# A change to a kernel

A Trainium2 kernel in raw Bass. Each change is traced through the code before it is run; then its result is given, and at the end why.

## The inputs

From the reference program:

~~~python
D_MODEL = 1024
BATCH = 1
SEQ = 256
DEPTH = 2
RET_HEADS = 4
RET_DK = 128
RET_DV = 128
FOX_HEADS = 8
FOX_DH = 64
D_FF = 2816
CHUNK = 128
Q_BLOCK = 128
ROPE_BASE = 10000.0
EPS = 1e-6
RET_QK = RET_HEADS * RET_DK
RET_V = RET_HEADS * RET_DV
FOX_W = FOX_HEADS * FOX_DH
IN_SPLITS = (RET_QK, RET_QK, RET_V, RET_V, FOX_W, FOX_W, FOX_W, FOX_HEADS, D_MODEL, D_MODEL)
IN_COLS = sum(IN_SPLITS)
GRID_W = 64
CTX_LEN = 256
HEAD_DIM = 64
A_Q_HEADS = 16
A_KV_HEADS = 4
A_GROUP = A_Q_HEADS // A_KV_HEADS
WINDOW = 128
BLOCK = 128
B_HEADS = D_MODEL // (2 * HEAD_DIM)
N_EXPERTS = 16
N_GROUPS = 4
GROUP_SIZE = N_EXPERTS // N_GROUPS
TOP_K = 2
GROUP_SCORE_K = 2
D_EXPERT = D_MODEL // 2
ROPE_THETA = 10000.0
N_A_LAYERS = (DEPTH + 1) // 2
N_B_LAYERS = DEPTH // 2
DEEPNORM_ALPHA = (2 * DEPTH) ** 0.25
DEEPNORM_BETA = (8 * DEPTH) ** -0.25
LN_EPS = 1e-6
SUBLN_EPS = 1e-5
NEG_INF = -1e30
ATTN_SCALE = HEAD_DIM ** -0.5
F32 = jnp.float32
_drawn_inputs = setup_inputs
def setup_inputs(seed=0):
    out = dict(first_inputs(seed))
    for name, value in second_inputs(seed + 1).items():
        if name != "x":
            out[name + "_2"] = value
    return out
def setup_inputs(seed=0):
    import zlib
    import numpy as np
    out = dict(_drawn_inputs(seed))
    spreads = {}
    factors = {'norm_ffn1': 3.225,
     'ret_norm': 16.758,
     'norm_ffn2': 3.668,
     'b_ada_2': 3.131,
     'sink_a_2': 56.348,
     'lambda_b_2': 6.026,
     'subln_b_2': 124.097,
     'b_forget': 3.361,
     'norm_final': 3.169}
    for name, (base, spread) in spreads.items():
        noise = np.random.default_rng([zlib.crc32(name.encode()), seed]).standard_normal(out[name].shape)
        drawn = base * np.exp(spread * noise) if base else spread * noise
        out[name] = __import__('jax').numpy.asarray(drawn.astype(out[name].dtype))
    for name, factor in factors.items():
        out[name] = (out[name] * factor).astype(out[name].dtype)
    return out
~~~

## The kernel

This version passes the check below. Parts that the changes do not touch are left out, as marked.

~~~python
from contextlib import ExitStack
import numpy as np
import concourse.bass as bass
from concourse import mybir
P = 128
D = 1024
FF = 2816
NE = 16
DE = 512
ALU = mybir.AluOpType
ACT = mybir.ActivationFunctionType
F32 = mybir.dt.float32
# ... lines 13 to 17 left out
ALPHA = 4.0 ** 0.25
# ... lines 19 to 60 left out
    def up(self, event=None, by=1):
        self.n += by
        if event is not None:
            self.also(event)
        return self.handle, by
    def also(self, event):
        assert event not in self.seen, event
        self.seen[event] = self.n
    def at(self, event):
        return self.handle, (1 if self.known is None else self.known[event])
    def last(self):
        return self.handle, self.n
# ... lines 73 to 75 left out
    def wait_ge(self, handle, value):
        if self.met.get(id(handle), 0) < value:
            self.met[id(handle)] = value
            self.e.wait_ge(handle, value)
class Banks:
    def __init__(self, ids):
        self.ids, self.i = ids, 0
    def take(self):
        self.i += 1
        return self.ids[(self.i - 1) % len(self.ids)]
NRAW = 4
SUB = 1024
NSPLIT = 5
# ... lines 89 to 95 left out
def build(nc, A, out, consts, decay, known):
    with ExitStack() as ctx:
# ... lines 98 to 108 left out
        XL = sb("XL", [P, 2, D])
        XC = sb("XC", [P, 2, D])
        HB = sb("HB", [P, 2, D])
        GB = sb("GB", [P, 2, D])
        SC = sb("SC", [P, 13700])
        CN = sb("CN", [P, sum(w for _, w in CONSTS)])
        SM = sb("SM", [P, 1340])
        CNT = sb("CNT", [P, 24], U32)
        IDX = sb("IDX", [P, 80], U32)
        ROW = sb("ROW", [P, 16], U32)
        MK = sb("MK", [P, 384], BF16)
        PS = [ctx.enter_context(nc.psum_tensor(f"PS{i}", [P, 512], F32)) for i in range(8)]
        HD = nc.dram_tensor("HD", [512, D], F32, kind="Internal").ap()
        MOD = nc.dram_tensor("MOD", [2, 2, 6144], F32, kind="Internal").ap()
        YD = nc.dram_tensor("YD", [NE * 512, D], F32, kind="Internal").ap()
# ... lines 124 to 126 left out
        first_in, const_in, ctx_in, fill_in, end_in, out_in = (count(n) for n in (
            "first_landed", "consts_landed", "ctx_landed", "fill_landed", "last_gains_landed", "out_landed"))
        bias_in, hid_in, fold_in, g1_in, g2_in = ([count(f"{n}{i}") for i in range(2)] for n in (
            "mod_bias_landed", "hidden_rows_landed", "fold_rows_landed", "attention_gate_landed", "expert_gate_landed"))
        x_in, mod_out, gain_in, hd_out, yd_out, yd_end, xg_in, yf_in, yg_in = ([count(f"{n}{i}") for i in range(2)] for n in (
            "x_landed", "mod_stored", "gain_landed", "hd_stored", "yd_stored", "yd_last_stored", "xg_landed",
            "first_results_landed", "second_results_landed"))
        more_pe, more_act, more_dve, more_gate, more_up, more_xg, more_yd = (count(f"more_{n}") for n in (
            "pe_done", "act_done", "dve_done", "gate_landed", "up_landed", "xg_landed", "yd_stored"))
        more_down = [count(f"more_down_landed{i}") for i in range(2)]
        C, at = {}, 0
# ... lines 138 to 140 left out
        ident = C["ident"]
# ... lines 142 to 149 left out
        stat = small(512)
# ... lines 151 to 173 left out
        def half_of(t, v):
            return t[:, 512 * v:512 * v + 512]
        bank = {}
        freed = [[] for _ in range(8)]
        chunks, parts, of = [], [], {}
# ... lines 179 to 181 left out
        def plan(name, w, k0, nk, c0, ncol, gain, whole=False):
# ... lines 183 to 248 left out
        def lo_parts(e, q, m, most=NSPLIT):
            for _ in range(min(most, until_low(m) - split_lo[0])):
                i = split_lo[0]
                j = splits[i]
                split_lo[0] += 1
                q.wait_ge(*hi_done.at(j))
                for c, g in chunk_cuts(j):
                    hi = HI[:, i % NSPLIT, c].bitcast(F32)
                    if g is None:
                        e.tensor_tensor(LO[:, i % NSPLIT, c], raw_of(j)[:, c], hi, ALU.subtract).then_inc(*lo_done.up())
                    else:
                        e.scalar_tensor_tensor(LO[:, i % NSPLIT, c], raw_of(j)[:, c], g, hi, ALU.mult,
                                               ALU.subtract).then_inc(*lo_done.up())
                lo_done.also(j)
# ... lines 263 to 290 left out
        def pe_free(q, b):
            for c, event in freed[b]:
                q.wait_ge(*c.at(event))
        def pe_gemm(e, q, name, w, k0, nk, c0, ncol, xh, xl, tiles, banks, first, last, gain=None):
# ... lines 295 to 314 left out
        def pe_proj(e, q, name, w, c0, ncol, xh, xl, tiles, banks, gain=None):
# ... lines 316 to 320 left out
        def pe_by_tile(e, q, name, w, c0, xh, xl, tiles, banks, ready, gain=None):
# ... lines 322 to 342 left out
        def pe_turn(e, q, name, srcs, rot):
            b = pe_bank(q, name, rot)
            pe_free(q, b)
            for k, s in enumerate(srcs):
                x = e.matmul(PS[b][:, k * P:k * P + P], s, ident, start=True, stop=True, is_transpose=True)
            x.then_inc(*pe.up(name))
            return b
        def pe_spin(e, q, n, rot):
            b = rot.take()
            pe_free(q, b)
            for _ in range(n):
                e.matmul(PS[b][:, 0:P], ident, ident, start=True, stop=True)
        def blocks(src, n=4, at=0):
            return [src[:, (at + k) * P:(at + k + 1) * P] for k in range(n)]
        def every(src, n, at=0):
# ... lines 358 to 376 left out
        def spread_rows(row):
            return row.partition_broadcast(P).rearrange("p a n -> p (a n)")
# ... lines 379 to 1263 left out
        def stream(g):
            return XL[:, g, :] if g < 2 else XC[:, g - 2, :]
        def mv(g, i):
            return stat[:, 16 * g + 12 + i:16 * g + 13 + i]
# ... lines 1268 to 1322 left out
        def dve_add_half(e, q, s, g, h, u, src, gate):
            xs = half_of(stream(g), h)
            e.tensor_tensor(u, src, half_of(gate, h), ALU.mult).then_inc(*dve.up(f"{s} gated {g}{h}"))
            q.wait_ge(*dve.last())
            e.scalar_tensor_tensor(xs, xs, ALPHA, u, ALU.mult, ALU.add).then_inc(*dve.up(f"{s} added {g}{h}"))
            q.wait_ge(*dve.last())
            e.bn_stats(stat[:, 16 * g + 6 * h:16 * g + 6 * h + 6], xs).then_inc(*dve.up())
        def dve_stats(e, q, s, g):
            q.wait_ge(*dve.last())
            e.bn_aggr(stat[:, 16 * g + 12:16 * g + 14], stat[:, 16 * g:16 * g + 12]).then_inc(*dve.up())
            q.wait_ge(*dve.last())
            e.tensor_scalar(mv(g, 1), mv(g, 1), 1.0, EPS, ALU.mult, ALU.add).then_inc(*dve.up(f"{s} var {g}"))
        def pool_stats(e, q, s, g):
            q.wait_ge(*dve.at(f"{s} var {g}"))
# ... lines 1337 to 1352 stand in the diff
            a, b = ta[:, 0:64 * nh], tb[:, 0:64 * nh]
# ... lines 1354 to 1369 left out
        HBS = [HB[:, 0, :], HB[:, 1, :]]
# ... lines 1371 to 1628 left out
        O_TILES = [(0, 1, 2, 3), (0, 1)]
# ... lines 1630 to 1688 left out
        def dve_hidden_lo(e, q, s, t):
            for h in range(2):
                dve_lo(e, q, f"{s} hT {t}{h}", tile(X4l, t)[:, 4 * h:4 * h + 4, :],
                       tile(X4h, t)[:, 4 * h:4 * h + 4, :])
# ... lines 1693 to 1716 left out
        x_t0, x_t1, x_gs, x_gsel = carve(256, 256, 16, 16, at=640, limit=2048)
        x_tmp = [x_t0, x_t1]
        x_g0, x_g1, x_y0, x_y1, x_f0, x_f1, x_f2, x_f3, x_s2 = carve(*[1024] * 8, 64, at=2048, limit=10628)
        x_g, x_y, x_fold = [x_g0, x_g1], [x_y0, x_y1], [(x_f0, x_f2), (SC[:, 10628:11652], SC[:, 11652:12676])]
# ... lines 1721 to 1726 stand in the diff
        x_T = [[FR[:, 2048 * i + 1024 * v:2048 * i + 1024 * v + 1024].rearrange("p (k t) -> p k t", k=8)
# ... lines 1728 to 1730 left out
        X_TILES = [4, 2]
        X_COLS, X_WIDE = [4, 3], [P, 64]
        def slots(l):
            return IDX[:, 64:64 + 2 * X_TILES[l]].rearrange("p (k t) -> p k t", k=2)
# ... lines 1735 to 1743 left out
        def dve_places(e, q, l):
# ... lines 1745 to 1754 left out
            row, col = (x.rearrange("p (k t) -> p k t", k=2) for x in (x_gs[:, 0:8], x_gsel[:, 0:8]))
            for i in range(2 * NT):
                e.tensor_scalar(x_row[i], C["iota"], row[:, i // NT, i % NT:i % NT + 1], None, ALU.is_equal).then_inc(*dve.up())
                e.tensor_scalar(x_tid[i][:, 0:w], C["iota"][:, 0:w], col[:, i // NT, i % NT:i % NT + 1],
                                C["tid"][:, i % NT:i % NT + 1], ALU.is_equal, ALU.mult).then_inc(*dve.up(f"{s} hot {i}"))
# ... lines 1760 to 1763 left out
        def more_raw(l, i):
            return RAW[:, (parts[edge[l] - 1][0] + 1 + i) % NRAW, :]
        def down_set(l, i):
# ... lines 1767 to 1776 stand in the diff
            key, col, step, top = x_y1[:, 0:n], x_y1[:, 64:72], x_y1[:, 72:88], x_y1[:, 96:104]
            same = x_y1[:, 512:512 + 8 * n].rearrange("p (i c) -> p i c", i=8)
# ... lines 1779 to 1781 left out
            e.tensor_scalar(key, C["iota"][:, 16:16 + n], -1.0, 64.0, ALU.mult, ALU.add).then_inc(*dve.up())
# ... lines 1783 to 1785 left out
# ... lines 1786 to 1791 stand in the diff
                e.tensor_scalar(CNT[:, 16:24], col, float(P), None, ALU.mult).then_inc(*dve.up())
            else:
                e.tensor_scalar(CNT[:, 16:24], col, 64.0, 1024.0, ALU.mult, ALU.add).then_inc(*dve.up())
            for j in (2, 3):
                e.tensor_scalar(step[:, 8 * j - 16:8 * j - 8], col, 16.0 * j, 16.0, ALU.is_ge, ALU.mult).then_inc(*dve.up())
            e.tensor_tensor(same, C["iota"][:, 16:16 + n].unsqueeze(1).to_broadcast([P, 8, n]),
                            col.unsqueeze(2).to_broadcast([P, 8, n]), ALU.is_equal).then_inc(*dve.up())
# ... lines 1799 to 1806 left out
        def further(e, q, l, mine, one, first=None, end=None, i=0):
# ... lines 1808 to 1822 left out
                        e.inc_swdge_sem([c.handle], [c.n - n], mode="add")
                    elif c.n > n:
                        e.sem_inc(c.handle, c.n - n)
# ... lines 1826 to 1841 stand in the diff
                    for k in range(8):
                        x = e.matmul(PS[2 + v][:, :], x_g[1][:, P * k:P * k + P],
                                     more_raw(l, 2 * v + k // 4)[:, 512 * (k % 4):512 * (k % 4) + 512], start=k == 0, stop=k == 7)
# ... lines 1845 to 1859 stand in the diff
                for v, landed in enumerate((more_gate, more_up)):
                    q.wait_ge(*landed.at(f"{s} w"))
                    for k in range(8):
                        for h in range(2):
                            c = 512 * (k % 4) + 256 * h
                            x = e.matmul(PS[2 + v][64 * h:64 * h + 64, 0:256], x_g[1][:, 64 * k:64 * k + 64],
                                         more_raw(l, 2 * v + k // 4)[:, c:c + 256], start=k == 0, stop=k == 7)
# ... lines 1867 to 1883 stand in the diff
            further(e, q, l, [more_pe], one, first)
            more_pe.also(f"m{l} all")
            q.wait_ge(*more_act.at(f"m{l} all"))
# ... lines 1887 to 1921 stand in the diff
                more_dve.also(f"{s} xT in")
                q.wait_ge(*more_pe.at(f"{s} ab 1"))
# ... lines 1924 to 1935 stand in the diff
                e.indirect_dma_start(out=x_g[0], out_offset=None, in_=HD[:, :],
                                     in_offset=bass.IndirectOffsetOnAxis(ap=IDX[:, 72 + i:73 + i], axis=0),
                                     bounds_check=511, oob_is_err=False).then_inc(*more_xg.up(f"{s} x", by=16))
# ... lines 1939 to 1941 left out
        def sp_further(e, q, l):
            n = parts[edge[l] - 1][0]
# ... lines 1944 to 1956 stand in the diff
                                *more_down[side_].up(by=16))
                    more_down[side_].also(f"{s} w")
                if l and i == 0:
# ... lines 1960 to 1966 stand in the diff
                        e.dma_start(more_raw(l, 2 * v + h).rearrange("p (k c) -> p k c", k=4),
                                    A[w][l, bass.ds(k, 1)].rearrange("e (p k) c -> p (e k) c", p=P)[
                                        :, 4 * h:4 * h + 4, :]).then_inc(*landed.up(by=16))
# ... lines 1970 to 2001 left out
        def pe_moe(e, q, l, rot):
# ... lines 2003 to 2067 left out
                freed[b] = [(dve, f"{s} pT {i} lo")]
# ... lines 2069 to 2074 stand in the diff
                    for name, w, user in (("a", "w_gate_2", act), ("b", "w_up_2", dve)):
# ... lines 2076 to 2081 stand in the diff
                    q.wait_ge(*dve.at(f"{s} pT {i - 1} lo"))
                    yb = [pe_bank(q, f"{s} y {i - 1}{h}", rot) for h in range(2)]
# ... lines 2084 to 2093 stand in the diff
                for g in range(2):
                    q.wait_ge(*xg_in[g].at(f"m0 x {14 + g}"))
                q.wait_ge(*more_xg.at("m0 all"))
# ... lines 2097 to 2128 left out
            for i in range(NE + 1):
# ... lines 2130 to 2135 stand in the diff
                if 0 < i < NE:
# ... lines 2137 to 2146 left out
                if i + 1 < NE:
# ... lines 2148 to 2172 stand in the diff
            q.wait_ge(*dve.at(f"{s} weights"))
            e.activation(ya, ya, ACT.Copy, scale=x_s2[:, 12 + t:13 + t]).then_inc(*act.up(f"{s} first {t}"))
        def act_add_second(e, q, t):
            yb = x_pair[t % 2][1]
            q.wait_ge(*yg_in[t % 2].at(f"m0 y {t}"))
            e.activation(yb, yb, ACT.Copy, scale=x_s2[:, 16 + t:17 + t]).then_inc(*act.up(f"m0 second {t}"))
        def pool_add_ctx(e, q, t):
            q.wait_ge(*act.at(f"m0 second {t}"))
            q.wait_ge(*g2_in[1].at("m0 gate 1"))
            for h in range(2):
                ya, yb = (half_of(y, h) for y in x_pair[t % 2])
# ... lines 2184 to 2186 left out
        def dve_add_ctx(e, q, t):
            for h in range(2):
                xs = half_of(stream(t), h)
                q.wait_ge(*pool.at(f"m0 gated {t}{h}"))
                e.scalar_tensor_tensor(xs, xs, ALPHA, half_of(x_pair[t % 2][0], h), ALU.mult, ALU.add).then_inc(
                    *dve.up(f"m0 added {t}{h}"))
# ... lines 2193 to 2220 stand in the diff
            big, eq = (x.rearrange("p (g i j) -> p g i j", i=4, j=4)[:, 0:n, :, :] for x in x_tmp)
# ... lines 2222 to 2305 left out
        def dve_weights(e, q, l):
# ... lines 2307 to 2319 left out
            if l == 1:
                for g in range(2):
# ... lines 2322 to 2337 stand in the diff
            e.tensor_scalar(none, PS[bank[f"{s} tokens"]][:, 0:NE], -0.5, BIG, ALU.is_ge, ALU.mult).then_inc(*dve.up())
            q.wait_ge(*dve.last())
            e.tensor_tensor(ROW[:, :], none, C["row"], ALU.add).then_inc(*dve.up(f"{s} rows"))
        def dve_moe(e, q, l):
# ... lines 2342 to 2358 left out
            for _ in dve_ada(e, q, s, X_FILL[l], x_stage):
# ... lines 2360 to 2365 stand in the diff
                    dve_fold_step(e, q, s, (i - 4) // 3, (i - 4) % 3, *x_fold[(i - 4) // 3], x_fold_t)
# ... lines 2367 to 2379 left out
                if i:
                    for k, m in enumerate(of[f"{s} y {i - 1}"]):
# ... lines 2382 to 2404 stand in the diff
            for t in range(NT):
# ... lines 2406 to 2422 left out
            if l == 1:
                for g in range(2):
                    q.wait_ge(*yf_in[g].at(f"m0 y {2 + g}"))
                    q.wait_ge(*yg_in[g].at(f"m0 y {2 + g}"))
            for i in range(NE - 2):
# ... lines 2428 to 2446 stand in the diff
        def sp_attn_gains(e, q, l, name):
            sp_gain(e, q, f"g {name}", A["ln_attn_g_2"][l:l + 1, :], 1)
            sp_gain(e, q, f"b {name}", A["ln_attn_b_2"][l:l + 1, :], 0)
        def sp_moe(e, q, l):
            s, NT = f"m{l}", X_TILES[l]
            for m in of[f"{s} router"]:
                load_chunks(e, q, m)
# ... lines 2454 to 2463 stand in the diff
                    for m in of[f"{s} a {i}"] + of[f"{s} b {i}"]:
# ... lines 2465 to 2467 left out
                        load_chunks(e, q, m)
# ... lines 2469 to 2474 stand in the diff
        b_turn = [b_p1, b_p0]
# ... lines 2476 to 2484 left out
        def pe_attn_b(e, q):
            s = "qb"
            rot, rot2 = Banks([0, 1, 2, 3]), Banks([4, 5, 6, 7])
# ... lines 2488 to 2492 left out
            for blk in range(6):
# ... lines 2494 to 2502 stand in the diff
                    q.wait_ge(*dve.at(f"{s} hT {t}1 lo"))
# ... lines 2504 to 2614 left out
        def dve_modulate_b(e, q, t):
            G, B = x_fold[0]
            q.wait_ge(*pool.at(f"m0 rstd {t}"))
            q.wait_ge(*dve.last())
            e.scalar_tensor_tensor(b_hid[t], stream(t), mv(t, 0), G, ALU.subtract, ALU.mult).then_inc(*dve.up())
            q.wait_ge(*dve.last())
            e.scalar_tensor_tensor(b_hid[t], b_hid[t], mv(t, 1), B, ALU.mult, ALU.add).then_inc(*dve.up(f"qb hid {t}"))
# ... lines 2622 to 2854 left out
~~~

## The check

Each version is built for the chip and then run in the instruction-level simulator with its race detector on. The run must end, and the outputs must be finite and agree with the reference within bounds. A version can fail by a data race, a semaphore race, a deadlock, NaN or inf, wrong values, a read of memory that it has not written, or a refusal by the build. The simulator fills memory that was never written with NaN and refuses most reads of bytes that still belong to an earlier tile. The race detector takes semaphore waits and drains, with what follows from them, as order. Queue order serves between TensorE's matmuls and transposes, except in the row-tile case below; on another engine it does not order a compute instruction's write after an earlier compute instruction's read, whatever the distance. It also counts as data races, when nothing orders them, two engines on one PSUM bank and 32-partition quadrant, reads included; two matmuls from different row tiles of one tiling mode into one bank and quadrant; and two Pool instructions in which different Q7 cores both read or both write the same 16 partitions, the cores being counted from each operand's start partition. A wait on an engine's compute instruction covers its earlier compute instructions. Most reads of SBUF or PSUM bytes last written under another tensor's name are refused, padding included.

## Change 1, to the kernel above

~~~diff
--- before.py
+++ after.py
@@ -1337,16 +1337,15 @@
             e.tensor_tensor(mv(g, 1), mv(g, 1), C["half"].to_broadcast([P, 1]), ALU.pow).then_inc(
                 *pool.up(f"{s} rstd {g}"))
         def dve_norms(e, q, s, gain, tiles):
-            row = XC if gain == "m1" else GB
             for g in tiles:
                 x = stream(g)
                 q.wait_ge(*pool.at(f"{s} rstd {g}"))
                 q.wait_ge(*(end_in.at("gains") if gain == "m1" else gain_in[1].at(f"g {gain}")))
-                e.scalar_tensor_tensor(x, x, mv(g, 0), row[:, 1, :], ALU.subtract, ALU.mult).then_inc(*dve.up())
+                e.scalar_tensor_tensor(x, x, mv(g, 0), GB[:, 1, :], ALU.subtract, ALU.mult).then_inc(*dve.up())
                 if gain != "m1":
                     q.wait_ge(*gain_in[0].at(f"b {gain}"))
                 q.wait_ge(*dve.last())
-                e.scalar_tensor_tensor(x, x, mv(g, 1), row[:, 0, :], ALU.mult, ALU.add).then_inc(
+                e.scalar_tensor_tensor(x, x, mv(g, 1), GB[:, 0, :], ALU.mult, ALU.add).then_inc(
                     *dve.up(f"{s} x {g}"))
         def dve_rope(e, q, src, nh, t, ta, tb, event):
             cos, sin = C["cos2"][:, 64 * t:64 * t + 64], C["sin2"][:, 64 * t:64 * t + 64]
@@ -1721,6 +1720,13 @@
         x_fold_t = SC[:, 12676:13700]
         x_s, x_p = ([half_of(f, b) for b in range(2)] for f in (x_f1, x_f3))
         x_pair = [(x_g0, x_g1), (x_y0, x_y1)]
+        x_early = [[(x_g0, x_g1), (x_fold_t, SC[:, 0:1024])], [(XC[:, 0, :], XC[:, 1, :]), (x_f0, x_f2)]]
+        x_gated = [[x_early[l][0][1], x_early[l][1][1]] for l in range(2)]
+        x_hot_T, x_hot_tmp, x_hot = SC[:, 512:1024], SC[:, 1184:1312], SC[:, 1536:2048]
+        x_ew, x_lw, x_lcol, x_mw = x_s2[:, 20:24], [x_s2[:, 24:28], x_s2[:, 28:32]], x_s2[:, 48:56], x_s2[:, 56:60]
+        LATE = (NE - 2, NE - 1)
+        def by_result(x):
+            return x.rearrange("p (k t) -> p k t", k=2)[:, :, 0:2]
         x_row = [x_y1[:, P * i:P * i + P] for i in range(8)]
         x_sel = x_f3[:, 512:592]
         x_tid = [x_f3[:, 64 * i:64 * i + 64] for i in range(8)]
@@ -1767,10 +1773,10 @@
             return i % 2 if l else 0
         def more_w(l, i):
             if l == 0:
-                return [SC[:, 0:1024], SC[:, 1024:2048], x_y1, x_fold_t]
+                return [more_raw(0, j)[:, 1024 * h:1024 * h + 1024] for j in range(2) for h in range(2)]
             if down_set(l, i):
-                return [SC[:, 0:1024], SC[:, 1024:2048], x_fold_t, GB[:, 0, :]]
-            return [x_f0, x_f2, *x_fold[1]]
+                return [*x_early[1][0], *x_early[1][1]]
+            return [SC[:, 0:1024], x_fold_t, *x_fold[1]]
         def dve_list(e, q, l):
             s, n, wide = f"m{l}", 16 * (X_COLS[l] - 1), X_WIDE[l]
             cf, tokens = x_s2[:, 32:48], PS[bank[f"{s} tokens"]][:, 16:16 + n]
@@ -1786,6 +1792,7 @@
             e.max(top, key).then_inc(*dve.up())
             q.wait_ge(*dve.last())
             e.tensor_scalar(col, top, -1.0, 64.0, ALU.mult, ALU.add).then_inc(*dve.up())
+            e.tensor_scalar(x_lcol, top, -1.0, 64.0, ALU.mult, ALU.add).then_inc(*dve.up())
             e.tensor_copy(CNT[:, 0:8], top).then_inc(*dve.up())
             q.wait_ge(*dve.last())
             if l == 0:
@@ -1826,16 +1833,35 @@
             q.met = met
         def pe_further(e, q, l):
             def first():
-                for b in range(8):
+                for b in range(4):
                     pe_free(q, b)
             def one(i, s, prev):
                 q.wait_ge(*more_xg.at(f"{s} x"))
+                if prev:
+                    q.wait_ge(*more_dve.at(f"{prev} gated"))
+                    if l == 0:
+                        q.wait_ge(*more_act.at(f"{prev} y in"))
                 for k, b in enumerate(every(x_g[0], 8) + every(x_g[0], 8, 4)):
                     x = e.matmul(PS[k // 4][:, P * (k % 4):P * (k % 4) + P], b, ident, start=True, stop=True,
                                  is_transpose=True)
                 x.then_inc(*more_pe.up(f"{s} xT"))
                 q.wait_ge(*more_dve.at(f"{s} xT in"))
                 (whole if l == 0 else strips)(i, s, prev)
+                q.wait_ge(*more_dve.at(f"{s} hot"))
+                for t in range(2):
+                    x = e.matmul(PS[3][:, P * t:P * t + P], x_hot[:, 256 + P * t:384 + P * t], ident, start=True, stop=True,
+                                 is_transpose=True)
+                x.then_inc(*more_pe.up(f"{s} hot T"))
+                q.wait_ge(*more_dve.at(f"{s} hot in"))
+                q.wait_ge(*more_dve.at(f"{s} gated"))
+                for t in range(2):
+                    for h in range(2):
+                        if l == 0:
+                            hot, y = x_hot[:, P * t:P * t + P], half_of(x_g[1], h)
+                        else:
+                            hot, y = x_hot[64 * h:64 * h + 64, P * t:P * t + P], x_y[0][64 * h:64 * h + 64, 0:512]
+                        x = e.matmul(PS[4 + 2 * t + h][:, :], hot, y, start=False, stop=False)
+                x.then_inc(*more_pe.up(f"{s} sum"))
             def whole(i, s, prev):
                 for v, landed in enumerate((more_gate, more_up)):
                     q.wait_ge(*landed.at(f"{s} w"))
@@ -1845,15 +1871,13 @@
                     x.then_inc(*more_pe.up(f"{s} ab {v}"))
                 q.wait_ge(*more_dve.at(f"{s} p"))
                 for k, b in enumerate(every(x_p[0], 4)):
-                    x = e.matmul(PS[4][:, P * k:P * k + P], b, ident, start=True, stop=True, is_transpose=True)
+                    x = e.matmul(PS[2][:, P * k:P * k + P], b, ident, start=True, stop=True, is_transpose=True)
                 x.then_inc(*more_pe.up(f"{s} pT"))
                 q.wait_ge(*more_dve.at(f"{s} pT in"))
                 q.wait_ge(*more_down[down_set(l, i)].at(f"{s} w"))
-                if prev:
-                    q.wait_ge(*more_act.at(f"{prev} y in"))
                 for h in range(2):
                     for k in range(4):
-                        x = e.matmul(PS[5 + h][:, :], x_p[1][:, P * k:P * k + P],
+                        x = e.matmul(PS[h][:, :], x_p[1][:, P * k:P * k + P],
                                      half_of(more_w(l, i)[k], h), start=k == 0, stop=k == 3)
                 x.then_inc(*more_pe.up(f"{s} y"))
             def strips(i, s, prev):
@@ -1867,17 +1891,15 @@
                     x.then_inc(*more_pe.up(f"{s} ab {v}"))
                 q.wait_ge(*more_dve.at(f"{s} p"))
                 for j in range(2):
-                    x = e.matmul(PS[4][:, P * j:P * j + P], x_p[0][:, P * j:P * j + P], ident, start=True, stop=True,
+                    x = e.matmul(PS[2][:, P * j:P * j + P], x_p[0][:, P * j:P * j + P], ident, start=True, stop=True,
                                  is_transpose=True)
                 x.then_inc(*more_pe.up(f"{s} pT"))
                 q.wait_ge(*more_dve.at(f"{s} pT in"))
                 q.wait_ge(*more_down[down_set(l, i)].at(f"{s} w"))
-                if prev:
-                    q.wait_ge(*more_act.at(f"{prev} y in"))
                 for k in range(4):
                     c = P * (k % 2) + 64 * (k // 2)
                     for h in range(2):
-                        x = e.matmul(PS[5][64 * h:64 * h + 64, :], x_p[1][:, c:c + 64], half_of(more_w(l, i)[k], h),
+                        x = e.matmul(PS[0][64 * h:64 * h + 64, :], x_p[1][:, c:c + 64], half_of(more_w(l, i)[k], h),
                                      start=k == 0, stop=k == 3)
                 x.then_inc(*more_pe.up(f"{s} y"))
             q.wait_ge(*dve.at(f"m{l} list"))
@@ -1887,35 +1909,55 @@
         def act_further(e, q, l):
             def first():
                 q.wait_ge(*dve.at(f"m{l} p 14"))
-                q.wait_ge(*yd_end[0].at(f"m{l} y 14"))
-                q.wait_ge(*fill_in.at("all"))
+                if l == 0:
+                    q.wait_ge(*yd_end[0].at(f"m{l} y 14"))
+                    q.wait_ge(*fill_in.at("all"))
+                    q.wait_ge(*dve.at("m0 gated 141"))
             def one(i, s, prev):
+                if prev and l == 0:
+                    q.wait_ge(*more_dve.at(f"{prev} gated"))
                 q.wait_ge(*more_pe.at(f"{s} ab 0"))
                 w = DE // (1 + l)
                 e.activation(x_s[0][:, 0:w], PS[2][:, 0:w], ACT.Silu).then_inc(*more_act.up(f"{s} silu"))
+                if l:
+                    return
                 q.wait_ge(*more_pe.at(f"{s} y"))
                 q.wait_ge(*more_yd.last())
-                for h in range(2 - l):
-                    e.activation(half_of(x_y[0], h), PS[5 + h][:, :], ACT.Copy).then_inc(*more_act.up())
+                for h in range(2):
+                    e.activation(half_of(x_y[0], h), PS[h][:, :], ACT.Copy).then_inc(*more_act.up())
                 more_act.also(f"{s} y in")
                 q.wait_ge(*more_act.last())
-                row = e.value_load(CNT[0:1, 16 + i:17 + i], min_val=NE * P, max_val=(X_TILES[l] * NE - 1) * P + 64 * l)
-                if l == 0:
-                    e.dma_start(YD[bass.ds(row, P), :], x_y[0]).then_inc(*more_yd.up(by=16))
-                else:
-                    for h in range(2):
-                        e.dma_start(YD[bass.ds(row, 64), 512 * h:512 * h + 512],
-                                    x_y[0][64 * h:64 * h + 64, 0:512]).then_inc(*more_yd.up(by=16))
+                row = e.value_load(CNT[0:1, 16 + i:17 + i], min_val=NE * P, max_val=(X_TILES[l] * NE - 1) * P)
+                e.dma_start(YD[bass.ds(row, P), :], x_y[0]).then_inc(*more_yd.up(by=16))
             q.wait_ge(*dve.at(f"m{l} list"))
-            further(e, q, l, [more_act, more_yd], one, first)
+            further(e, q, l, [more_act] if l else [more_act, more_yd], one, first)
             more_act.also(f"m{l} all")
             more_yd.also(f"m{l} all")
         def dve_further(e, q, l):
             def first():
                 q.wait_ge(*pe.at(f"m{l} done"))
+                q.wait_ge(*pe.at(f"m{l} late 11"))
+                if l:
+                    q.wait_ge(*yd_out[0].at("m1 y 12"))
             def one(i, s, prev):
+                w, wide = DE // (1 + l), X_WIDE[l]
+                if prev:
+                    q.wait_ge(*more_pe.at(f"{prev} sum"))
+                row, mine = by_result(x_gs[:, 0:8]), x_mw.rearrange("p (k t) -> p k t", k=2)
+                e.tensor_scalar(mine, by_result(x_gsel[:, 0:8]), x_lcol[:, i:i + 1], None, ALU.is_equal).then_inc(*more_dve.up())
+                q.wait_ge(*more_dve.last())
+                e.tensor_tensor(mine, mine, by_result(x_s2[:, 12:20]), ALU.mult).then_inc(*more_dve.up())
+                q.wait_ge(*more_dve.last())
+                slot = C["iota"][:, P - wide:P].unsqueeze(1).to_broadcast([P, P // wide, wide])
+                for t in range(2):
+                    hot, tmp = (x.rearrange("p (a c) -> p a c", c=wide) for x in (x_hot[:, 256 + P * t:384 + P * t], x_hot_tmp))
+                    e.tensor_scalar(hot, slot, row[:, 0, t:t + 1], mine[:, 0, t:t + 1], ALU.is_equal, ALU.mult).then_inc(*more_dve.up())
+                    e.tensor_scalar(tmp, slot, row[:, 1, t:t + 1], mine[:, 1, t:t + 1], ALU.is_equal, ALU.mult).then_inc(*more_dve.up())
+                    q.wait_ge(*more_dve.last())
+                    e.tensor_tensor(hot, hot, tmp, ALU.add).then_inc(*more_dve.up())
+                    q.wait_ge(*more_dve.last())
+                more_dve.also(f"{s} hot")
                 q.wait_ge(*more_pe.at(f"{s} xT"))
-                w, wide = DE // (1 + l), X_WIDE[l]
                 for h in range(2):
                     e.tensor_copy(x_g[1][:, 4 * wide * h:4 * wide * h + 4 * wide].rearrange("p (k t) -> p k t", k=4),
                                   PS[h][:, :].rearrange("p (k t) -> p k t", k=4)[:, :, P - wide:P]).then_inc(*more_dve.up())
@@ -1924,12 +1966,26 @@
                 q.wait_ge(*more_act.at(f"{s} silu"))
                 e.tensor_tensor(x_p[0][:, 0:w], x_s[0][:, 0:w], PS[3][:, 0:w], ALU.mult).then_inc(*more_dve.up(f"{s} p"))
                 q.wait_ge(*more_pe.at(f"{s} pT"))
-                e.tensor_copy(x_p[1][:, 0:w], PS[4][:, 0:w]).then_inc(*more_dve.up(f"{s} pT in"))
+                e.tensor_copy(x_p[1][:, 0:w], PS[2][:, 0:w]).then_inc(*more_dve.up(f"{s} pT in"))
+                q.wait_ge(*more_pe.at(f"{s} hot T"))
+                e.tensor_copy(x_hot[:, 0:256], PS[3][:, 0:256]).then_inc(*more_dve.up(f"{s} hot in"))
+                q.wait_ge(*more_pe.at(f"{s} y"))
+                for h in range(2):
+                    if l == 0:
+                        q.wait_ge(*more_act.at(f"{s} y in"))
+                        e.tensor_tensor(half_of(x_g[1], h), half_of(x_y[0], h), half_of(HBS[0], h), ALU.mult).then_inc(*more_dve.up())
+                    else:
+                        at_ = slice(64 * h, 64 * h + 64)
+                        e.tensor_tensor(x_y[0][at_, 0:512], PS[0][at_, :], HBS[0][at_, 512 * h:512 * h + 512], ALU.mult).then_inc(
+                            *more_dve.up())
+                more_dve.also(f"{s} gated")
             q.wait_ge(*dve.at(f"m{l} list"))
             further(e, q, l, [more_dve], one, first)
         def pool_further(e, q, l):
             def first():
                 q.wait_ge(*pe.at(f"m{l} xT 141"))
+                if l == 0:
+                    q.wait_ge(*dve.at("m0 z 01"))
             def one(i, s, prev):
                 if prev:
                     q.wait_ge(*more_pe.at(f"{prev} xT"))
@@ -1944,13 +2000,15 @@
             def one(i, s, prev):
                 k, side_, last = e.value_load(CNT[0:1, 8 + i:9 + i], min_val=0, max_val=NE - 1), down_set(l, i), i - 1 - l
                 def down():
-                    q.wait_ge(*dve.at(f"m{l} slots"))
                     if l == 0:
-                        q.wait_ge(*yd_end[1].at(f"m{l} y 15"))
+                        q.wait_ge(*more_pe.at(f"{s} ab 0"))
+                    else:
+                        q.wait_ge(*act.at("m1 hot in"))
                     if last >= 0:
                         q.wait_ge(*more_pe.at(f"m{l} more {last} y"))
                     if side_:
-                        q.wait_ge(*dve.at("o1 x 1"))
+                        q.wait_ge(*dve.at("m1 z 11"))
+                        q.wait_ge(*pe.at("m1 late 11"))
                     for h in range(4):
                         e.dma_start(more_w(l, i)[h], A["w_down_2"][l, bass.ds(k, 1)].rearrange(
                             ("e (p k) c -> p (e k) c", "e (k p) c -> p (e k) c")[l], p=P)[:, h, :]).then_inc(
@@ -1960,7 +2018,7 @@
                     down()
                 for v, (w, landed) in enumerate((("w_gate_2", more_gate), ("w_up_2", more_up))):
                     if prev:
-                        q.wait_ge(*more_pe.at(f"{prev} ab {v}"))
+                        q.wait_ge(*more_pe.at(f"{prev} y" if l == 0 else f"{prev} ab {v}"))
                     else:
                         q.wait_ge(*lo_done.at(last_part(n if v else n - 2)))
                     for h in range(2):
@@ -2069,6 +2127,10 @@
             for i in range(NE + 1):
                 if 0 < i < NE:
                     weighed_T(i - 1)
+                if i == 4:
+                    q.wait_ge(*dve.at(f"{s} hot"))
+                    b = pe_turn(e, q, f"{s} hot T", blocks(x_hot_T), rot)
+                    freed[b] = [(act, f"{s} hot in")]
                 if i < NE:
                     xh, xl = x_T[i % 2]
                     q.wait_ge(*dve.at(f"{s} xT {i}1 lo"))
@@ -2076,6 +2138,8 @@
                         b = pe_bank(q, f"{s} {name} {i}", rot)
                         pe_proj(e, q, f"{s} {name} {i}", (w, l, i), 0, DE, xh, xl, [0], [b])
                         freed[b] = [(user, f"{s} {'silu' if name == 'a' else 'p'} {i}")]
+                    if i == NE - 1:
+                        rot = Banks([0, 1, 2, 3])
                 if i + 1 < NE:
                     gather_T(i + 1)
                 if i:
@@ -2084,10 +2148,27 @@
                     pe_down(e, q, f"{s} y {i - 1}", ("w_down_2", l, i - 1), *x_pT[(i - 1) % 2], yb,
                             (lambda: weighed_T(NE - 1)) if i == NE - 1 else None)
                     for h in range(2):
-                        freed[yb[h]] = [(act, f"{s} y in {i - 1}{h}")]
+                        freed[yb[h]] = [(dve, f"{s} gated {i - 1}{h}") if l and i - 1 in LATE else (act, f"{s} y in {i - 1}{h}")]
             pe.also(f"{s} done")
             edge.append(len(parts))
+            q.wait_ge(*act.at(f"{s} hot in"))
+            for t in range(2):
+                for n, late in enumerate(LATE):
+                    for h in range(2):
+                        if n == 0:
+                            pe_free(q, 4 + 2 * t + h)
+                        q.wait_ge(*dve.at(f"{s} gated {late}{h}"))
+                        x = e.matmul(PS[4 + 2 * t + h][:, :], x_hot[:, 256 * n + P * t:256 * n + P * t + P],
+                                     half_of(x_gated[l][n], h), start=n == 0, stop=False)
+                        if n:
+                            x.then_inc(*pe.up(f"{s} late {t}{h}"))
             pe_further(e, q, l)
+            none = MK[0:1, 1:129]
+            for t in range(2):
+                for h in range(2):
+                    e.matmul(PS[4 + 2 * t + h][:, :], none, none.unsqueeze(1).to_broadcast([1, 4, P]), start=False,
+                             stop=True).then_inc(*pe.up(f"{s} sum {t}{h}"))
+                    freed[4 + 2 * t + h] = [(dve, f"{s} added {t}{h}")]
         def act_moe(e, q, l):
             s, NT = f"m{l}", X_TILES[l]
             if l == 1:
@@ -2130,6 +2211,9 @@
                 if i == 1:
                     for _ in fill:
                         pass
+                if i == 4:
+                    q.wait_ge(*pe.at(f"{s} hot T"))
+                    e.activation(x_hot, PS[bank[f"{s} hot T"]][:, :], ACT.Copy).then_inc(*act.up(f"{s} hot in"))
                 if l == 0 and i == 3:
                     for w in range(2):
                         act_fold_rows(e, q, s, 1, (1, 0), w, *x_fold[w])
@@ -2148,25 +2232,80 @@
                     gather_hi(i + 1)
                 if i:
                     y = x_y[(i - 1) % 2]
+                    if i == NE - 1:
+                        act_add_early(e, q, l, 0)
                     for k, m in enumerate(of[f"{s} y {i - 1}"]):
                         if i == NE - 1 and k == 2:
                             weighed_hi(NE - 1)
                         hi_parts(e, q, m)
-                    for h in range(2):
+                    if i == NE - 1 and l:
+                        act_add_early(e, q, l, 1)
+                    for h in range(0 if l and i - 1 in LATE else 2):
                         q.wait_ge(*pe.at(f"{s} y {i - 1}{h} 0"))
                         if i > 2:
                             q.wait_ge(*yd_out[(i - 1) % 2].at(f"{s} y {i - 3}"))
                         e.activation(half_of(y, h), PS[bank[f"{s} y {i - 1}{h}"]][:, :], ACT.Copy).then_inc(
                             *act.up(f"{s} y in {i - 1}{h}"))
-                    if i > NE - 2:
-                        q.wait_ge(*act.last())
+                    if l == 0 and i == NE - 1:
+                        act_add_early(e, q, l, 1)
+                    if l == 0 and i > NE - 2:
+                        q.wait_ge(*act.at(f"{s} y in {i - 1}1"))
                         e.dma_start(YD[(i - 1) * P:i * P, :], y).then_inc(
                             *yd_end[(i - 1) % 2].up(f"{s} y {i - 1}", by=16))
             act_further(e, q, l)
             if l == 0:
                 hi_parts(e, q, of["qb p0"][0])
-            for t in range(2):
-                act_add_up(e, q, l, t)
+        def act_add_early(e, q, l, t):
+            q.wait_ge(*dve.at(f"m{l} early weights"))
+            for k, landed in enumerate((yf_in, yg_in)):
+                y = x_early[l][t][k]
+                q.wait_ge(*landed[t].at(f"m{l} y {t}"))
+                e.activation(y, y, ACT.Copy, scale=x_ew[:, 2 * k + t:2 * k + t + 1]).then_inc(
+                    *act.up(f"m{l} {('first', 'second')[k]} {t}"))
+        def pool_add_early(e, q, l, t):
+            s = f"m{l}"
+            q.wait_ge(*act.at(f"{s} second {t}"))
+            q.wait_ge(*g2_in[0].at(f"{s} gate 0"))
+            for h in range(2):
+                ya, yb = (half_of(y, h) for y in x_early[l][t])
+                e.tensor_tensor(ya, ya, yb, ALU.add).then_inc(*pool.up(f"{s} summed {t}{h}"))
+                q.wait_ge(*pool.last())
+                e.tensor_tensor(ya, ya, half_of(HBS[0], h), ALU.mult).then_inc(*pool.up(f"{s} early {t}{h}"))
+        def pool_norm_early(e, q, l, t):
+            x, gain = stream(t), ("o0 again", "o1")[l]
+            e.tensor_scalar(x, x, mv(t, 0), mv(t, 1), ALU.subtract, ALU.mult).then_inc(*pool.up())
+            q.wait_ge(*gain_in[1].at(f"g {gain}"))
+            q.wait_ge(*pool.last())
+            e.tensor_tensor(x, x, GB[:, 1, :], ALU.mult).then_inc(*pool.up())
+            q.wait_ge(*gain_in[0].at(f"b {gain}"))
+            q.wait_ge(*pool.last())
+            e.tensor_tensor(x, x, GB[:, 0, :], ALU.add).then_inc(*pool.up(f"o{l} x {t}"))
+        def dve_add_early(e, q, l, t):
+            for h in range(2):
+                xs = half_of(XL[:, t, :], h)
+                q.wait_ge(*pool.at(f"o{l} x {t}"))
+                q.wait_ge(*pool.at(f"m{l} early {t}{h}"))
+                e.scalar_tensor_tensor(xs, xs, ALPHA, half_of(x_early[l][t][0], h), ALU.mult, ALU.add).then_inc(
+                    *dve.up(f"m{l} z {t}{h}"))
+        def dve_gate_late(e, q, l, n):
+            s = f"m{l}"
+            for h in range(2):
+                q.wait_ge(*g2_in[0].at(f"{s} gate 0"))
+                q.wait_ge(*pool.at(f"{s} summed {n}{h}"))
+                if l == 0:
+                    q.wait_ge(*act.at(f"{s} y in {LATE[n]}{h}"))
+                else:
+                    q.wait_ge(*pe.at(f"{s} y {LATE[n]}{h} 0"))
+                y = half_of(x_y[n], h) if l == 0 else PS[bank[f"{s} y {LATE[n]}{h}"]][:, :]
+                e.tensor_tensor(half_of(x_gated[l][n], h), y, half_of(HBS[0], h),
+                                ALU.mult).then_inc(*dve.up(f"{s} gated {LATE[n]}{h}"))
+        def dve_add_late(e, q, l, t, h):
+            s, xs = f"m{l}", half_of(XL[:, t, :], h)
+            q.wait_ge(*pe.at(f"{s} sum {t}{h}"))
+            q.wait_ge(*dve.at(f"{s} z {t}{h}"))
+            e.tensor_tensor(xs, xs, PS[4 + 2 * t + h][:, :], ALU.add).then_inc(*dve.up(f"{s} added {t}{h}"))
+            q.wait_ge(*dve.last())
+            e.bn_stats(stat[:, 16 * t + 6 * h:16 * t + 6 * h + 6], xs).then_inc(*dve.up())
         def act_add_up(e, q, l, t):
             s, ya = f"m{l}", x_pair[t % 2][0]
             q.wait_ge(*yf_in[t % 2].at(f"{s} y {t}"))
@@ -2193,28 +2332,11 @@
                 q.wait_ge(*dve.last())
                 e.bn_stats(stat[:, 16 * t + 6 * h:16 * t + 6 * h + 6], xs).then_inc(*dve.up())
             dve_stats(e, q, "m0", t)
-        def dve_add_results(e, q, l, t):
-            s, (ya, yb) = f"m{l}", x_pair[t % 2]
-            q.wait_ge(*act.at(f"{s} first {t}"))
-            q.wait_ge(*yg_in[t % 2].at(f"{s} y {t}"))
-            e.scalar_tensor_tensor(ya, yb, x_s2[:, 16 + t:17 + t], ya, ALU.mult, ALU.add).then_inc(
-                *dve.up(f"{s} results {t}"))
-        def dve_add_gated(e, q, l, t, h):
-            s, us = f"m{l}", half_of(x_pair[t % 2][0], h)
-            q.wait_ge(*g2_in[t // 2].at(f"{s} gate {t // 2}"))
-            q.wait_ge(*dve.at(f"{s} results {t}"))
-            dve_add_half(e, q, s, t, h, us, us, HBS[t // 2])
-        def dve_add_up(e, q, l, t):
-            dve_add_results(e, q, l, t)
-            for h in range(2):
-                dve_add_gated(e, q, l, t, h)
-            dve_stats(e, q, f"m{l}", t)
         def pool_take(e, q, l, t):
             s, side = f"m{l}", slots(l)
             for k in range(2):
-                if t > 1:
-                    q.wait_ge(*dve.at(f"{s} added {t - 2}1"))
-                e.indirect_dma_start(out=x_pair[t % 2][k], out_offset=None, in_=YD[0:X_TILES[l] * NE * P, :],
+                e.indirect_dma_start(out=(x_pair[t % 2] if t > 1 else x_early[l][t])[k], out_offset=None,
+                                     in_=YD[0:(X_TILES[l] if t > 1 else 1) * NE * P, :],
                                      in_offset=bass.IndirectOffsetOnAxis(ap=side[:, k, t:t + 1], axis=0)).then_inc(
                                          *(yg_in if k else yf_in)[t % 2].up(f"{s} y {t}", by=16))
         def dve_top(e, q, b, n, ranks, lim):
@@ -2322,16 +2444,30 @@
                     q.wait_ge(*yf_in[g].at(f"m0 y {2 + g}"))
                     q.wait_ge(*yg_in[g].at(f"m0 y {2 + g}"))
             if l == 0:
-                e.tensor_copy(slots(l)[:, 0, :], sl0).then_inc(*dve.up())
-                e.tensor_copy(slots(l)[:, 1, :], sl1).then_inc(*dve.up(f"{s} slots"))
-            else:
-                row, col, start = (x.rearrange("p (k t) -> p k t", k=2)[:, :, 0:NT]
-                                   for x in (x_gs[:, 0:8], x_gsel[:, 0:8], x_gs[:, 8:16]))
-                e.tensor_scalar(start, col, 64.0, 960.0, ALU.mult, ALU.add).then_inc(*dve.up())
-                q.wait_ge(*dve.last())
-                e.scalar_tensor_tensor(start, col, float(P), start, ALU.mult, ALU.min).then_inc(*dve.up())
-                q.wait_ge(*dve.last())
-                e.tensor_tensor(slots(l), start, row, ALU.add).then_inc(*dve.up(f"{s} slots"))
+                e.tensor_copy(slots(l)[:, 0, 2:4], sl0[:, 2:4]).then_inc(*dve.up())
+                e.tensor_copy(slots(l)[:, 1, 2:4], sl1[:, 2:4]).then_inc(*dve.up())
+            col, slot, ww, early = (by_result(x) for x in (x_gsel[:, 0:8], x_s2[:, 4:12], x_s2[:, 12:20], x_ew))
+            q.wait_ge(*dve.last())
+            e.tensor_scalar(early, col, NE - 2.5, None, ALU.is_lt).then_inc(*dve.up())
+            for n, late in enumerate(LATE):
+                e.tensor_scalar(by_result(x_lw[n]), col, float(late), None, ALU.is_equal).then_inc(*dve.up())
+            q.wait_ge(*dve.last())
+            e.tensor_tensor(slots(l)[:, :, 0:2], slot, early, ALU.mult).then_inc(*dve.up(f"{s} slots"))
+            for n in range(2):
+                e.tensor_tensor(by_result(x_lw[n]), by_result(x_lw[n]), ww, ALU.mult).then_inc(*dve.up())
+            e.tensor_tensor(early, early, ww, ALU.mult).then_inc(*dve.up(f"{s} early weights"))
+        def dve_hot(e, q, l):
+            s, row = f"m{l}", by_result(x_gs[:, 0:8])
+            for n in range(2):
+                for t in range(2):
+                    hot, share = x_hot_T[:, 256 * n + P * t:256 * n + P * t + P], by_result(x_lw[n])
+                    e.tensor_scalar(hot, C["iota"], row[:, 0, t:t + 1], share[:, 0, t:t + 1], ALU.is_equal, ALU.mult).then_inc(*dve.up())
+                    e.tensor_scalar(x_hot_tmp, C["iota"], row[:, 1, t:t + 1], share[:, 1, t:t + 1], ALU.is_equal,
+                                    ALU.mult).then_inc(*dve.up())
+                    q.wait_ge(*dve.last())
+                    e.tensor_tensor(hot, hot, x_hot_tmp, ALU.add).then_inc(*dve.up())
+                    q.wait_ge(*dve.last())
+            dve.also(f"{s} hot")
         def dve_rows(e, q, l):
             s, none = f"m{l}", x_z[7][:, 0:NE]
             q.wait_ge(*dve.last())
@@ -2360,6 +2496,8 @@
                 pass
             gather_lo(0)
             for i in range(NE + 1):
+                if i == 3:
+                    dve_hot(e, q, l)
                 if l == 0 and i == 4:
                     q.wait_ge(*mod_out[0].at("mod 10"))
                 if l == 0 and 4 <= i < 10:
@@ -2382,23 +2520,30 @@
                         if i == NE - 1 and k == 2:
                             dve_lo(e, q, f"{s} pT {i}", x_pT[i % 2][1], x_pT[i % 2][0])
                         lo_parts(e, q, m)
-            dve_norms(e, q, f"o{l}", ("o0 again", "o1")[l], O_TILES[l])
+            dve_gate_late(e, q, l, 0)
+            dve_add_early(e, q, l, 0)
+            if l == 1:
+                dve_add_early(e, q, l, 1)
+            dve_gate_late(e, q, l, 1)
             dve_further(e, q, l)
+            for h in range(2):
+                dve_add_late(e, q, l, 0, h)
+            dve_stats(e, q, s, 0)
             if l == 0:
+                dve_add_early(e, q, 0, 1)
+                q.wait_ge(*pe.at("m0 sum 11"))
+                dve_modulate_b(e, q, 0)
+            for h in range(2):
+                dve_add_late(e, q, l, 1, h)
+            dve_stats(e, q, s, 1)
+            if l == 0:
+                dve_hidden_lo(e, q, "qb", 0)
+                lo_parts(e, q, of["qb p0"][0], 1)
+                dve_modulate_b(e, q, 1)
                 lo_parts(e, q, of["qb p0"][0])
-                dve_add_up(e, q, 0, 0)
-                dve_add_results(e, q, 0, 1)
-                dve_modulate_b(e, q, 0)
-                dve_add_gated(e, q, 0, 1, 0)
-                dve_hidden_lo(e, q, "qb", 0)
-                dve_add_gated(e, q, 0, 1, 1)
-                dve_stats(e, q, "m0", 1)
-                dve_modulate_b(e, q, 1)
                 dve_hidden_lo(e, q, "qb", 1)
+                dve_norms(e, q, "o0", "o0 again", (2, 3))
             else:
-                for t in range(2):
-                    dve_add_up(e, q, l, t)
-            if l == 1:
                 dve_norms(e, q, s, s, (0, 1))
         def pool_moe(e, q, l):
             s, NT = f"m{l}", X_TILES[l]
@@ -2428,19 +2573,30 @@
                 if i + 4 < NE:
                     gather(i + 4)
                 scatter(i)
+                if i in (NE - 5, NE - 4):
+                    pool_norm_early(e, q, l, i - (NE - 5))
+            for i in (12, 13):
+                q.wait_ge(*yd_out[i % 2].at(f"{s} y {i}"))
+            q.wait_ge(*dve.at(f"{s} slots"))
+            if l == 0:
+                q.wait_ge(*pe.at("m0 xT 151"))
+                q.wait_ge(*dve.at("m0 fold 1"))
+                q.wait_ge(*act.at("m0 hot in"))
+            for t in range(2):
+                pool_take(e, q, l, t)
+            for t in range(2):
+                pool_add_early(e, q, l, t)
             pool_further(e, q, l)
-            for i in (14, 15):
-                q.wait_ge(*pe.at(f"{s} xT {i}1"))
-                q.wait_ge(*yd_out[i % 2].at(f"{s} y {i - 2}"))
-                q.wait_ge(*yd_end[i % 2].at(f"{s} y {i}"))
-            q.wait_ge(*more_yd.at(f"{s} all"))
-            q.wait_ge(*dve.at(f"{s} slots"))
-            for t in range(2):
-                pool_take(e, q, l, t)
-            for t in range(2):
-                pool_stats(e, q, s, t)
-                if l == 0:
-                    pool_take(e, q, l, t + 2)
+            pool_stats(e, q, s, 0)
+            if l == 0:
+                for i in (14, 15):
+                    q.wait_ge(*yd_end[i % 2].at(f"{s} y {i}"))
+                q.wait_ge(*more_yd.at(f"{s} all"))
+                q.wait_ge(*pe.at("m0 sum 11"))
+                pool_take(e, q, l, 2)
+            pool_stats(e, q, s, 1)
+            if l == 0:
+                pool_take(e, q, l, 3)
         def sp_ffn_gains(e, q, l, name):
             sp_gain(e, q, f"g {name}", A["ln_ffn_g_2"][l:l + 1, :], 1)
             sp_gain(e, q, f"b {name}", A["ln_ffn_b_2"][l:l + 1, :], 0)
@@ -2454,10 +2610,6 @@
             if l == 0:
                 q.wait_ge(*dve.at("o0 fold 1"))
                 sp_ffn_gains(e, q, l, "m0")
-            else:
-                q.wait_ge(*pe.at("qb pv 15"))
-                for row, slot in ((A["ln_ffn_g_2"], 1), (A["ln_ffn_b_2"], 0)):
-                    e.dma_start(XC[:, slot, :], spread_rows(row[1:2, :])).then_inc(*end_in.up("gains" if slot == 0 else None, by=16))
             sp_ada(e, q, s, X_FILL[l])
             for i in range(NE + 1):
                 if i < NE:
@@ -2469,6 +2621,10 @@
                 if l == 0 and i == 12:
                     q.wait_ge(*dve.at("m0 fold 1"))
                     sp_attn_gains(e, q, 0, "o0 again")
+            if l == 1:
+                q.wait_ge(*pool.at("o1 x 1"))
+                for row, slot in ((A["ln_ffn_g_2"], 1), (A["ln_ffn_b_2"], 0)):
+                    e.dma_start(GB[:, slot, :], spread_rows(row[1:2, :])).then_inc(*end_in.up("gains" if slot == 0 else None, by=16))
             sp_further(e, q, l)
         b_q, b_k, b_tok2, b_p0, b_p1, b_pt0, b_pt1 = carve(2048, 4096, 1024, 1024, 1024, 512, 512, limit=10240)
         b_p, b_pt, b_tok = [b_p0, b_p1, b_tok2], [b_pt0, b_pt1], [b_tok2[:, 0:512], b_tok2[:, 512:1024], b_pt0, b_pt1]
@@ -2494,9 +2650,6 @@
                 tiles = b_tiles(blk)
                 def ready(t):
                     if blk == 0:
-                        if t == 0:
-                            q.wait_ge(*dve.at("m0 var 0"))
-                            pe_spin(e, q, 9, rot2)
                         pe_hidden_T(e, q, s, (t,), b_hid, rot2)
                     if t == 2:
                         pe_hidden_T(e, q, s, (2, 3), HBS, rot2)
~~~

### Trace

1. The hunks, in order.
 - `dve_norms` reads GB for every gain.
 - New SC/XC views: `x_early`, `x_gated`, `x_hot*`, `x_ew`, `x_lw`, `x_lcol`, `x_mw`; and the pair `LATE`.
 - `more_w` moves to RAW (l=0) or to SC, XC, x_f0 and x_f2 (l=1).
 - `dve_list` writes `x_lcol`.
 - `pe_further`, `act_further` and `dve_further` use banks 0-3 for work and sum into 4-7. `pool_further` and `sp_further` get new waits.
 - `pe_moe` adds a hot transpose at i == 4, `rot` 0-3 from i == 15, the late matmuls and a closing matmul.
 - `act_moe` scales early results; new pool/DVE helpers follow.
 - `pool_take` targets `x_early` for t < 2; `dve_weights` builds slots and shares, and `dve_hot` is added.
 - The tails of DVE, Pool and SP are reordered; the spin in `pe_attn_b` goes.

2. Space inside SC. `carve(256, 256, 16, 16, at=640)` ends at 1184. `x_hot_tmp` takes 1184:1312 and `x_hot` 1536:2048, below `at=2048`. `x_hot_T` 512:1024 covers part of `x_t0` and `x_t1`, the routing temporaries. In `x_s2` (64 wide) the new columns 20:32, 48:56 and 56:60 avoid 4:20 and the list's 32:48. No printed use collides.

3. Slot values. Column 13 gives `early` = 1 and column 14 gives 0, because of `NE - 2.5` = 13.5. The highest early row is 13·128+127 = 1791. Later columns get row 0 and weight 0. `by_result` takes columns 0,1 and 4,5 of each 8, matching `x_s2[:, 12 + t]` and `16 + t`; `x_ew[2k + t]` matches its own 2×2 layout. In layer 1 `x_s2[:, 4:12]` is read where the old code formed slots from `col` and `row`; the lines that fill it are left out.

4. Does the early gather race with the late YD stores? In layer 0 it reads `YD[0:NE*P]`, and y 14 and y 15 go to `YD[(i - 1) * P:i * P, :]` from the Activation queue. At i == 15, Activation runs `act_add_early(0)`, the copies of y 14, then `act_add_early(e, q, l, 1)`, and only then `dma_start`. Both early calls wait `yf_in` and `yg_in`, so all four gathers have landed before the store. Further rows come later still. In layer 1 neither late result is stored. Scatters 12 and 13 are waited through `yd_out`. Closed on those waits.

5. Gather destinations. Layer 0, t=0 is x_g0/x_g1, after `pe.at("m0 xT 151")`. For t=1, `x_fold_t` follows "m0 fold 1", and SC 0:1024, containing `x_hot_T`, follows "m0 hot in", which itself follows the PE transpose. Layer 1 uses XC and x_f0/x_f2. The earlier XC load waited only "qb pv 15", and y 12 and y 13 come after that attention. The layer-0 takes for t=2 and t=3 follow "m0 sum 11", both `yd_end` and `more_yd`, so x_g1 and x_y have been consumed.

6. Who overwrites the second result? `x_gated[l][n]` is `x_early[l][n][1]`. `dve_gate_late` waits `pool summed {n}{h}`, the last read of that half, and reads y after "y in" (l=0) or the PE result (l=1). Ordered by half.

7. Bank cycle in layer 1. After i == 15's a and b, `rot` starts at 0: y 14 takes banks 0 and 1. If `weighed_T(15)` takes one bank, 2, y 15 takes 3 and 0. Bank 0 is freed by DVE "gated 140", issued only after the DVE loop. Can DVE be stuck before it? At i == 16 it only splits y 15, whose slots need PE to have consumed y 14; that work precedes. "gated 140" needs "summed 00", then Activation's early scaling at i == 15, then the gather after y 13. No edge returns to y 15. No deadlock.

8. Does i == 4 block? PE waits `dve.at(hot)`, produced at DVE i == 3; Activation waits the transpose, which PE issues before a 4. No cycle.

9. Accumulation in banks 4-7. The n == 0 late matmul has `start=True` after `pe_free`; everything after it uses `start=False`. `further` writes only banks 0-3 otherwise, so no other start clears these bits. In layer 1 the added matmuls contract 64 rows, h=0 from partition 0 and h=1 from 64, and banks 4+2t+h separate them, so two such row tiles never share a bank. The PSUM page of the Trainium skill says a start clears the whole bank for the quadrants written, and that needs no more than this one start.

10. The closing matmul is K=1 from `MK[0:1, 1:129]`. It uses 32 rows, not the 64-row mode, so the one-tiling-mode clash does not apply. It adds zero only if those mask entries are zero. The lines filling MK are left out; the name `none` fits zeros, but nothing printed proves it.

11. One further trip, layer 0. xT goes to banks 0 and 1, ab to 2 and 3. pT overwrites bank 2 after "p", which followed silu. Hot T overwrites bank 3 after "p", and y overwrites 0 and 1 after "xT in". On the next trip, PE waits "gated" and "y in" before the transposes. `x_g[1]` takes the gated product after "y", once ab has read it, and the next DVE copy waits "sum". Down weights land in `more_raw` 0 and 1 after "ab 0"; both next loads wait `{prev} y`.

12. One further trip, layer 1. `slot` uses iota 64..127; the removed formula gave column 16 a start of 1984, which with row 64 reaches 2048, so the rows agree. The doubled 64-wide hot block transposes into both halves, matching `x_y[0][64h...]`. `more_w` set 1 waits "m1 z 11" and "m1 late 11"; set 0 waits "m1 hot in". x_y[0] waits "m1 y 12". Ordered.

13. GB and XL. Pool norms at i = 11 and 12 multiply and add in XL after the gains, in layer 0 those loaded on SP at i == 12. SP's loads need only earlier consumption, so there is no cycle. In layer 1, GB is reloaded after `pool.at("o1 x 1")`, the last reader. `dve_add_early` waits "o{l} x".

14. Layer-0 tail. DVE "added 1h" precedes `dve_hidden_lo`, so PE's banks 4-7 come free. `dve_modulate_b(0)` waits "m0 sum 11" and rstd 0, which Pool issues without needing "m0 var 1". x_f0 and x_f2 keep the fold in layer 0. RAW reuse after `further` rests on unprinted waits.

15. Forecast: the printed orderings hold. The riskiest new access is the early YD gather against the y 14 store, closed by `act_add_early(e, q, l, 1)` before the `dma_start`. The remaining doubts are the mask zeros, the layer-1 slot columns and unprinted RAW waits. A pass is expected.

Verdict before the run: it passes the check (chance of passing: 71 in 100).

### Result

The version passed the check.

## Why change 1 passed

A near version failed with a data race:

~~~text
PsumBankConflict: PSUM bank conflict (core 0): DVE READ(PS0) and the earlier Activation READ(PS0) both use PSUM bank 0, partitions 0-31, and nothing orders them: the earlier instruction is Activation instruction #1517 and engine DVE is only synchronized with Activation instructions through #1516.
Prior Instruction I-15916 : ACT Activation wait:S[yd_stored0]>=112 out=[dt.float32@SC_set+4096:[[13700, 128], [1, 512]]] in=[dt.float32@PS0_set:[[512, 128], [1, 512]], 0, 1, 0] func=ActivationFunctionType.Copy  update:S[act_done]++1
[cut]
~~~

From that version to this one (the hunks that bear on the fault; 4 others are left out):

~~~diff
--- before.py
+++ after.py
@@ -1913,5 +1913,8 @@
                     q.wait_ge(*yd_end[0].at(f"m{l} y 14"))
                     q.wait_ge(*fill_in.at("all"))
+                    q.wait_ge(*dve.at("m0 gated 141"))
             def one(i, s, prev):
+                if prev and l == 0:
+                    q.wait_ge(*more_dve.at(f"{prev} gated"))
                 q.wait_ge(*more_pe.at(f"{s} ab 0"))
                 w = DE // (1 + l)
@@ -1970,5 +1973,6 @@
                 for h in range(2):
                     if l == 0:
-                        e.tensor_tensor(half_of(x_g[1], h), PS[h][:, :], half_of(HBS[0], h), ALU.mult).then_inc(*more_dve.up())
+                        q.wait_ge(*more_act.at(f"{s} y in"))
+                        e.tensor_tensor(half_of(x_g[1], h), half_of(x_y[0], h), half_of(HBS[0], h), ALU.mult).then_inc(*more_dve.up())
                     else:
                         at_ = slice(64 * h, 64 * h + 64)
@@ -2145,7 +2149,5 @@
                             (lambda: weighed_T(NE - 1)) if i == NE - 1 else None)
                     for h in range(2):
-                        freed[yb[h]] = [] if l and i - 1 in LATE else [(act, f"{s} y in {i - 1}{h}")]
-                        if i - 1 in LATE:
-                            freed[yb[h]].append((dve, f"{s} gated {i - 1}{h}"))
+                        freed[yb[h]] = [(dve, f"{s} gated {i - 1}{h}") if l and i - 1 in LATE else (act, f"{s} y in {i - 1}{h}")]
             pe.also(f"{s} done")
             edge.append(len(parts))
@@ -2288,11 +2293,14 @@
                 q.wait_ge(*g2_in[0].at(f"{s} gate 0"))
                 q.wait_ge(*pool.at(f"{s} summed {n}{h}"))
-                q.wait_ge(*pe.at(f"{s} y {LATE[n]}{h} 0"))
-                e.tensor_tensor(half_of(x_gated[l][n], h), PS[bank[f"{s} y {LATE[n]}{h}"]][:, :], half_of(HBS[0], h),
+                if l == 0:
+                    q.wait_ge(*act.at(f"{s} y in {LATE[n]}{h}"))
+                else:
+                    q.wait_ge(*pe.at(f"{s} y {LATE[n]}{h} 0"))
+                y = half_of(x_y[n], h) if l == 0 else PS[bank[f"{s} y {LATE[n]}{h}"]][:, :]
+                e.tensor_tensor(half_of(x_gated[l][n], h), y, half_of(HBS[0], h),
                                 ALU.mult).then_inc(*dve.up(f"{s} gated {LATE[n]}{h}"))
         def dve_add_late(e, q, l, t, h):
             s, xs = f"m{l}", half_of(XL[:, t, :], h)
             q.wait_ge(*pe.at(f"{s} sum {t}{h}"))
-            q.wait_ge(*more_pe.at(f"{s} all"))
             q.wait_ge(*dve.at(f"{s} z {t}{h}"))
             e.tensor_tensor(xs, xs, PS[4 + 2 * t + h][:, :], ALU.add).then_inc(*dve.up(f"{s} added {t}{h}"))
~~~

The easiest break was in layer 0, where both Activation and DVE need each late result. The message's rule, that two engines may not use one PSUM bank and partitions unordered, reads included, agrees with the PSUM page.

Activation copies the result from PSUM to `x_y`. Here `dve_gate_late` first takes `q.wait_ge(*act.at(f"{s} y in {LATE[n]}{h}"))`, then reads `half_of(x_y[n], h)` in SBUF. Only layer 1 reads the bank on DVE, and there `range(0 if l and i - 1 in LATE else 2)` drops the Activation copy. Each late bank thus has one reader.

The near version waited there for the gate, for Pool and for PE, but not for the Activation copy, then read `PS[bank[...]]` in both layers. Its Activation instruction writes SC+4096, which is x_y0, and waits `yd_stored0>=112`, seven stores of 16, which is y 12. It is therefore the layer-0 copy of y 14, half 0. The DVE instruction is not printed; `dve_gate_late` is the likely one.

In layer 0 the further loop gets the same treatment: DVE waits `{s} y in` and reads `x_y[0]`. Moving the reads to SBUF creates an overwrite hazard, which Activation's waits on "m0 gated 141" and `{prev} gated` close. PE can then free the layer-0 bank on "y in" alone.

On a chip. No chip run of this version is shown, and a pass in the simulator leaves that open.

The trace in hindsight. Step 6 comes nearest to deciding: it quotes that DVE reads y after "y in" in layer 0 and the PE result in layer 1. It uses that only for overwriting of the second result, and does not ask whether Activation and DVE read one bank unordered. Step 11 likewise follows PE's writes to banks 0 and 1 without naming their two readers, and leaves out the overwrite of `x_y[0]`. Step 15's riskiest access, the early YD gather, is soundly closed but is not where the near version broke.

The pass answers, for the simulator, the doubts about MK's entries in step 10, the layer-1 slot columns in step 3 and RAW reuse in step 14. These, and parts of steps 5 and 7, rested on left-out lines.

To carry over. When a change gives a PSUM result a second reading engine, check that the two reads of that bank and quadrant are ordered; if the second reader moves to the SBUF copy, check that the copy's next writer waits for it.
